# A change to a kernel

A Trainium2 kernel in Tile. Each change is traced through the code before it is run; then its result is given, and at the end why.

## The inputs

From the reference program:

~~~python
D_MODEL = 2048
BATCH = 1
SEQ = 512
DEPTH = 1
HEAD_DIM = 64
N_FOX_HEADS = 16
N_DIL_HEADS = 16
FOX_WIDTH = N_FOX_HEADS * HEAD_DIM
DIL_WIDTH = N_DIL_HEADS * HEAD_DIM
MIX_WIDTH = FOX_WIDTH + DIL_WIDTH
ROPE_THETA = 500000.0
ROPE_DIM = HEAD_DIM // 4
DILATED_PAIRS = ((128, 1), (512, 4), (2048, 16))
Q_BLOCK = 128
PEER_HEADS = 8
PEER_N_KEYS = 128
PEER_N_EXPERTS = PEER_N_KEYS * PEER_N_KEYS
PEER_KEY_DIM = 256
PEER_HALF = PEER_KEY_DIM // 2
PEER_TOPK = 16
PEER_TOKEN_BLOCK = 128
RMS_EPS = 1e-6
IN_COLS = 3 * FOX_WIDTH + N_FOX_HEADS + 3 * DIL_WIDTH
kernel_name = 'hybrid_fox_dilated_peer_block'
_drawn_inputs = setup_inputs
def setup_inputs(seed: int = 0) -> dict:
    key = jax.random.key(seed)
    ks = jax.random.split(key, 16)
    f32 = jnp.float32
    x = jax.random.normal(ks[0], (BATCH, SEQ, D_MODEL), f32)
    attn_norm_gain = 1.0 + 0.02 * jax.random.normal(ks[1], (DEPTH, D_MODEL), f32)
    w_in = jax.random.normal(ks[2], (DEPTH, D_MODEL, IN_COLS), f32) * D_MODEL ** -0.5
    forget_bias = jax.random.uniform(ks[3], (DEPTH, N_FOX_HEADS), f32, 1.0, 6.0)
    fox_out_gain = 1.0 + 0.02 * jax.random.normal(ks[4], (DEPTH, FOX_WIDTH), f32)
    dil_out_gain = 1.0 + 0.02 * jax.random.normal(ks[5], (DEPTH, DIL_WIDTH), f32)
    w_out = jax.random.normal(ks[6], (DEPTH, MIX_WIDTH, D_MODEL), f32) * MIX_WIDTH ** -0.5
    ffn_norm_gain = 1.0 + 0.02 * jax.random.normal(ks[7], (DEPTH, D_MODEL), f32)
    peer_query = jax.random.normal(ks[8], (DEPTH, D_MODEL, PEER_HEADS * PEER_KEY_DIM), f32) * D_MODEL ** -0.5
    peer_sub_keys = jax.random.normal(ks[9], (DEPTH, PEER_HEADS, 2, PEER_N_KEYS, PEER_HALF), f32) * PEER_HALF ** -0.5
    peer_down = jax.random.normal(ks[10], (DEPTH, PEER_N_EXPERTS, D_MODEL), f32) * D_MODEL ** -0.5
    peer_up = jax.random.normal(ks[11], (DEPTH, PEER_N_EXPERTS, D_MODEL), f32) * (PEER_HEADS * PEER_TOPK) ** -0.5
    final_norm_gain = 1.0 + 0.02 * jax.random.normal(ks[12], (D_MODEL,), f32)
    return {'x': x, 'attn_norm_gain': attn_norm_gain, 'w_in': w_in, 'forget_bias': forget_bias,
            'fox_out_gain': fox_out_gain, 'dil_out_gain': dil_out_gain, 'w_out': w_out,
            'ffn_norm_gain': ffn_norm_gain, 'peer_query': peer_query, 'peer_sub_keys': peer_sub_keys,
            'peer_down': peer_down, 'peer_up': peer_up, 'final_norm_gain': final_norm_gain}
def setup_inputs(seed=0):
    import zlib
    import numpy as np
    out = dict(_drawn_inputs(seed))
    spreads = {}
    factors = {'fox_out_gain': 17.021,
     'dil_out_gain': 16.622,
     'ffn_norm_gain': 32.107,
     'final_norm_gain': 8.471}
    for name, (base, spread) in spreads.items():
        noise = np.random.default_rng([zlib.crc32(name.encode()), seed]).standard_normal(out[name].shape)
        drawn = base * np.exp(spread * noise) if base else spread * noise
        out[name] = __import__('jax').numpy.asarray(drawn.astype(out[name].dtype))
    for name, factor in factors.items():
        out[name] = (out[name] * factor).astype(out[name].dtype)
    return out
~~~

## The kernel

This version passes the check below.

~~~python
from contextlib import ExitStack
import concourse.bass as bass
import concourse.tile as tile
from concourse import mybir
from concourse.masks import make_identity
from concourse._compat import with_exitstack
F32 = mybir.dt.float32
F32R = mybir.dt.float32r
I32 = mybir.dt.int32
U32 = mybir.dt.uint32
AF = mybir.ActivationFunctionType
ALU = mybir.AluOpType
AX = mybir.AxisListType
PSUM = bass.MemoryType.PSUM
DRAM = bass.MemoryType.DRAM
P = 128
S = 512
NB = S // P
D = 2048
NK = D // P
HD = 64
NH = 16
W = NH * HD
EPS = 1e-6
NEG = -3.0e38
PH = 8
TK = 16
HK = PH * TK
NE1 = 128
NEXP = NE1 * NE1
GC = 32
ND = 352
NDB = -(-ND // P)
NGC = ND // GC
NTC = S // GC
GB = NB - 1
NE = 32
EB = GB - 1
E0 = P - NE
ER = P // NE
EH = 128 // ER
HOLD = 10
SPILL = 18
PACE = mybir.DependencyInfo(mybir.DependencyClass.Sync, mybir.DependencyReason.SCHED_ONLY)
CAND = [(0, 1, 16), (1, 1, 8), (2, 1, 5), (3, 1, 4), (4, 1, 3), (5, 3, 2), (8, 8, 1)]
NCAND = sum(n * m for _, n, m in CAND)
@with_exitstack
def peer_block(ctx, tc, x, x_t, w_qk, w_v, w_fg, w_o, w_pq, sub_keys, down_t, down, up_t, up,
               gains, fox_bias, ffn_row, fin_row, cos_t, sin_t, dil_mask, fox_mask, out, dbg=None):
    nc = tc.nc
    dbg = dbg or {}
    V, A, PE, G, DMA = nc.vector, nc.scalar, nc.tensor, nc.gpsimd, nc.sync
    const = ctx.enter_context(tc.tile_pool(name="const", bufs=1))
    wts = ctx.enter_context(tc.tile_pool(name="wts", bufs=1))
    dram = ctx.enter_context(tc.tile_pool(name="scratch", bufs=1, space=DRAM))
    small = ctx.enter_context(tc.tile_pool(name="small", bufs=1))
    ident = const.tile([P, P], F32, name="ident")
    make_identity(nc, ident)
    gn = const.tile([P, 3 * NK], F32, name="gn")
    DMA.dma_start(gn, gains)
    mhalf = const.tile([P, NB], F32, name="mhalf")
    G.memset(mhalf, -0.5)
    ahead = []
    def fetch(src, pool):
        raw = pool.tile([P, 1024], F32, tag="raw", name="raw", bufs=3)
        DMA.dma_start(raw, src)
        return raw
    def load_split(src, lo_on=None, pool=None, bufs=2):
        pool = pool or wts
        raw = ahead.pop(0) if ahead else fetch(src, pool)
        if isinstance(raw, tuple):
            return raw
        hi = pool.tile([P, 1024], F32R, tag="hi", name="hi", bufs=bufs)
        lo = pool.tile([P, 1024], F32R, tag="lo", name="lo", bufs=bufs)
        A.activation(hi, raw, AF.Copy)
        (lo_on or V).tensor_tensor(lo, raw, hi.bitcast(F32), ALU.subtract)
        return hi, lo
    def mm3(ps, a, b, first, last):
        PE.matmul(ps, a[1], b[0], start=first, stop=False)
        PE.matmul(ps, a[0], b[1], start=False, stop=False)
        return PE.matmul(ps, a[0], b[0], start=False, stop=last)
    def rstd_of(ss, n, name, width=NB):
        m = small.tile([P, NB], F32, tag="ms", name=f"ms_{name}", bufs=2)
        V.tensor_scalar(m[:, :width], ss, 1.0 / n, EPS, ALU.mult, ALU.add)
        r = small.tile([P, NB], F32, tag="rstd", name=f"rstd_{name}", bufs=2)
        G.tensor_tensor(r[:, :width], m[:, :width], mhalf[:, :width], ALU.pow)
        return r
    def diag_of(r, t, name):
        d = small.tile([P, P], F32, tag="diag", name=f"diag_{name}{t}", bufs=4)
        V.tensor_scalar(d, ident, r[:, t:t + 1], None, ALU.mult)
        return d
    act = tc.tile_pool(name="act", bufs=1)
    act_p = act.__enter__()
    xn = [act_p.tile([P, NK, S], F32R, name=f"xn{i}") for i in range(2)]
    def split_gain(dst, k, ps, gain):
        A.activation(dst[0][:, k, :], ps, AF.Copy, scale=gain)
        V.scalar_tensor_tensor(dst[1][:, k, :], ps, gain, dst[0][:, k, :].bitcast(F32), ALU.mult, ALU.subtract)
    ps_cm = tc.tile_pool(name="ps_a", bufs=1, space=PSUM)
    psa = ps_cm.__enter__()
    def bank(tag, name):
        return psa.tile([P, S], F32, tag=tag, name=name, bufs={"mm": 4, "s": 3, "o": 1}[tag])
    wf = wts.tile([P, NK, NH], F32, tag="raw", name="wf", bufs=3)
    DMA.dma_start(wf, w_fg)
    def dil_bank(n, name):
        return bank("mm", name)
    def fox_bank(n, name):
        return bank(("s", "s", "s", "o")[n % 4], name)
    with tc.tile_pool(name="xin", bufs=1, side="right") as xp:
        ones = xp.tile([P, P], F32, name="ones")
        G.memset(ones, 1.0)
        rps = bank("s", "rps")
        for t in range(NB):
            xx = xp.tile([P, D], F32, tag="x", name=f"x{t}", bufs=4)
            DMA.dma_start(xx, x[t * P:(t + 1) * P])
            junk = xp.tile([P, D], F32, name="junk", bufs=1)
            ss = xp.tile([P, 1], F32, name=f"ss{t}")
            A.activation(junk, xx, AF.Square, accum_out=ss)
            dg = diag_of(rstd_of(ss, D, f"x{t}", 1), 0, f"x{t}")
            PE.matmul(rps[:, t * P:(t + 1) * P], ones, dg, start=True, stop=True)
        xt = []
        for q in range(4):
            xx = xp.tile([P, 4, S], F32, name=f"xt{q}")
            DMA.dma_start(xx, x_t[:, q * 4:(q + 1) * 4])
            xt.append(xx)
            if q < 2:
                ahead.append(fetch(w_v[0, q], wts))
        rb = xp.tile([P, S], F32, name="rb")
        A.copy(rb, rps)
        ahead.append(load_split(None))
        ahead.insert(0, ahead.pop())
        for k in range(NK):
            xx = xt[k // 4][:, k % 4]
            (G if k % 2 else V).tensor_tensor(xx, xx, rb, ALU.mult)
            A.activation(xn[0][:, k], xx, AF.Copy, scale=gn[:, k:k + 1])
            V.scalar_tensor_tensor(xn[1][:, k], xx, gn[:, k:k + 1], xn[0][:, k].bitcast(F32), ALU.mult, ALU.subtract)
    mix_cm = tc.tile_pool(name="mixed", bufs=1, side="right")
    mix_p = mix_cm.__enter__()
    mixed = mix_p.tile([P, NB, D], F32, name="mixed")
    aug_d = dram.tile([NH, 6, 2, S], F32, name="aug_d")
    with tc.tile_pool(name="heads", bufs=1, side="right") as hp_:
        v_all = hp_.tile([P, NB, 2 * NH, HD + 2], F32, name="v_all")
        G.memset(v_all[:, :, :, HD:], 1.0)
        cosf = hp_.tile([P, S], F32, name="cosf")
        sinf = hp_.tile([P, S], F32, name="sinf")
        dmask = hp_.tile([P, 2, S], F32, tag="mask", name="dmask")
        for tl, src in ((cosf, cos_t), (sinf, sin_t), (dmask, dil_mask)):
            A.dma_start(tl, src)
        fb = hp_.tile([NH, 1], F32, name="fb")
        A.dma_start(fb, fox_bias)
        with tc.tile_pool(name="gate", bufs=1, side="right") as gp:
            wfh = gp.tile([P, NK, NH], F32R, name="wfh")
            wfl = gp.tile([P, NK, NH], F32R, name="wfl")
            A.activation(wfh, wf, AF.Copy)
            V.tensor_tensor(wfl, wf, wfh.bitcast(F32), ALU.subtract)
            fps = bank("s", "fps")
            for k in range(NK):
                mm3(fps[:NH], (wfh[:, k], wfl[:, k]), (xn[0][:, k], xn[1][:, k]), k == 0, k == NK - 1)
            def gt(name, dt=F32):
                return gp.tile([NH, S], dt, name=name)
            f, na, e, u, w1, w2, c = (gt(n) for n in ("f", "na", "e", "u", "w1", "w2", "c"))
            V.tensor_scalar(f, fps[:NH], fb, None, ALU.add)
            V.scalar_tensor_tensor(na, f, -1.0, f, ALU.mult, ALU.min)
            A.activation(e, na, AF.Exp)
            V.tensor_scalar(u, e, 1.0, None, ALU.add)
            A.activation(w1, u, AF.Ln)
            V.scalar_tensor_tensor(w2, u, -1.0, e, ALU.add, ALU.subtract)
            V.reciprocal(na, u)
            V.tensor_tensor(w2, w2, na, ALU.mult)
            V.tensor_tensor(w1, w1, w2, ALU.subtract)
            V.tensor_scalar(f, f, 0.0, None, ALU.min)
            V.tensor_tensor(f, f, w1, ALU.subtract)
            V.memset(u, 1.0)
            V.tensor_tensor_scan(c, u, f, 0.0, ALU.mult, ALU.add)
            ch, cl, nch, ncl, one = (gt(n, F32R) for n in ("ch", "cl", "nch", "ncl", "one"))
            A.activation(ch, c, AF.Copy)
            V.tensor_tensor(cl, c, ch.bitcast(F32), ALU.subtract)
            A.activation(nch, ch.bitcast(F32), AF.Copy, scale=-1.0)
            V.tensor_scalar(ncl, cl.bitcast(F32), -1.0, None, ALU.mult)
            A.activation(one, u, AF.Copy)
            for r, row in enumerate(((one, ch), (one, cl), (nch, one), (ncl, one), (one, one), (one, one))):
                for j, tl in enumerate(row):
                    A.dma_start(aug_d[:, r, j, :], tl.bitcast(F32))
            for g in range(4):
                pv = [bank("mm", f"pv{g}{t}") for t in range(NB)]
                for pc in range(8):
                    hi, lo = load_split(w_v[g, pc])
                    for t in range(NB):
                        for kk in range(2):
                            k = pc * 2 + kk
                            sl = slice(kk * S, (kk + 1) * S)
                            mm3(pv[t], tuple(z[:, k, t * P:(t + 1) * P] for z in xn),
                                (hi[:, sl], lo[:, sl]), k == 0, k == NK - 1)
                for t in range(NB):
                    (V.tensor_copy if t % 2 else A.copy)(v_all[:, t, g * 8:(g + 1) * 8, :HD], pv[t].rearrange("p (h d) -> p h d", h=8))
        with tc.tile_pool(name="att", bufs=1, side="right") as ap:
            rt = ap.tile([P, S], F32, name="rt")
            G.memset(rt, 0.0)
            def project(c):
                ps = bank("mm", f"mm{c}")
                for half in range(2):
                    hi, lo = load_split(w_qk[c, :, half * 1024:(half + 1) * 1024])
                    for kk in range(8):
                        k = half * 8 + kk
                        sl = slice(kk * P, (kk + 1) * P)
                        mm3(ps, (hi[:, sl], lo[:, sl]), (xn[0][:, k], xn[1][:, k]), k == 0, k == NK - 1)
                return ps
            def head(qk, r, mask, live, vh, ocol, nm):
                ka, qa, kx, qx = (qk[:, j] for j in range(4))
                st = ap.tile([P, 2 * NB], F32, tag="st", name=f"st_{nm}", bufs=4)
                for i in range(NB):
                    n = (i + 1) * P
                    sp = bank("s", f"s_{nm}{i}")
                    PE.matmul(sp[:, :n], qa[:r, i * P:n], ka[:r, :n], start=True, stop=True)
                    V.tensor_tensor_reduce(out=sp[:, :n], in0=sp[:, :n], in1=mask[:, 0, S - n:], scale=1.0, scalar=NEG,
                                           op0=ALU.add, op1=ALU.max, accum_out=st[:, i:i + 1])
                mt = bank("s", f"m_{nm}")
                PE.transpose(mt[:NB, :P], st[:, 0:NB], ident)
                mr = ap.tile([NB, 2, P], F32R, tag="mr", name=f"mr_{nm}", bufs=1)
                A.activation(mr[:, 0], mt[:NB, :P], AF.Copy, scale=-1.0)
                V.scalar_tensor_tensor(mr[:, 1], mt[:NB, :P], -1.0, mr[:, 0].bitcast(F32), ALU.mult, ALU.subtract)
                for j in range(2):
                    DMA.dma_start(qa[r + j:r + j + 1].rearrange("o (b t) -> o b t", b=NB).bitcast(F32),
                                  mr[:, j].bitcast(F32))
                pts = []
                for kb in range(NB):
                    n = S - kb * P
                    ks = slice(kb * P, (kb + 1) * P)
                    sp = bank("s", f"w_{nm}{kb}")
                    PE.matmul(sp[:, :n], kx[:, ks], qx[:, kb * P:], start=True, stop=False)
                    PE.matmul(sp[:, :n], ka[:r + 2, ks], qa[:r + 2, kb * P:], start=False, stop=True)
                    w = min(n, live)
                    V.tensor_tensor(sp[:, :w], sp[:, :w], mask[:, 1, :w], ALU.add)
                    pt = ap.tile([P, n], F32, tag=f"pt{kb}", name=f"pt_{nm}{kb}", bufs=2)
                    A.activation(pt, sp[:, :n], AF.Exp)
                    pts.append(pt)
                op = bank("o", f"o_{nm}")[:, :NB * (HD + 2)].rearrange("p (b d) -> p b d", b=NB)
                for i in range(NB):
                    for kb in range(i + 1):
                        PE.matmul(op[:, i], pts[kb][:, (i - kb) * P:(i - kb + 1) * P], v_all[:, kb, vh],
                                  start=kb == 0, stop=kb == i)
                rd = st[:, NB:].unsqueeze(2)
                V.reciprocal(rd, op[:, :, HD:HD + 1])
                V.tensor_tensor(mixed[:, :, ocol:ocol + HD], op[:, :, :HD], rd.broadcast_to([P, NB, HD]), ALU.mult)
            mss = small.tile([P, 2, NB, 2], F32, name="mss")
            def squares(half):
                for t in range(NB):
                    for q in range(2):
                        src = mixed[:, t, half * W + q * S:half * W + (q + 1) * S]
                        junk = ap.tile([P, S], F32, tag="pt0", name="sqj", bufs=2)
                        if t % 2:
                            V.scalar_tensor_tensor(junk, src, 1.0, src, ALU.mult, ALU.mult,
                                                   accum_out=mss[:, half, t, q:q + 1])
                        else:
                            A.activation(junk, src, AF.Square, accum_out=mss[:, half, t, q:q + 1])
            mix_r = {}
            def mix_rows(half):
                ss = small.tile([P, NB], F32, name=f"gss{half}")
                V.tensor_reduce(ss, mss[:, half], AX.X, ALU.add)
                mix_r[half] = small.tile([P, NB], F32, name=f"mixr{half}")
                V.tensor_copy(mix_r[half], rstd_of(ss, W, f"g{half}"))
            def mix_transpose(half):
                for k in range(half * 8, half * 8 + 8):
                    ps = (dil_bank if half else fox_bank)(k, f"mt{k}")
                    for t in range(NB):
                        PE.transpose(ps[:, t * P:(t + 1) * P], mixed[:, t, k * P:(k + 1) * P], ident)
                    split_gain(mx, k, ps, gn[:, NK + k:NK + k + 1])
            for c in range(8):
                qks = [ap.tile([P, 4, S], F32R, tag="qk", name=f"qkd{2 * c + z}", bufs=3) for z in range(2)]
                for j in range(2):
                    ps = project(2 * c + j)
                    xr = ap.tile([P, S], F32, tag="xr", name=f"xr{c}{j}", bufs=1)
                    A.activation(xr, ps, AF.Copy, scale=0.125 if j == 0 else 1.0)
                    for b0 in (0, HD):
                        DMA.dma_start(rt[b0:b0 + 8], xr[b0 + 8:b0 + 16])
                        DMA.dma_start(rt[b0 + 8:b0 + 16], xr[b0:b0 + 8])
                    V.tensor_tensor(rt, rt, sinf, ALU.mult)
                    V.tensor_tensor(xr, xr, cosf, ALU.mult)
                    V.tensor_tensor(xr, xr, rt, ALU.add)
                    for z in range(2):
                        qk, src = qks[z], xr[z * HD:(z + 1) * HD]
                        top, bot = qk[:HD, 3 - j], qk[HD:, 3 - j]
                        A.activation(qk[:HD, 1 - j], src, AF.Copy)
                        A.activation(bot if j == 0 else top, src, AF.Copy)
                        if j == 0:
                            hi = (qk[:HD, 1], bot)[z]
                        else:
                            hi = (qk[:HD, 0], bot)[z]
                            if z:
                                A.activation(bot, src, AF.Copy)
                        V.tensor_tensor(top if j == 0 else bot, src, hi.bitcast(F32), ALU.subtract)
                for z in range(2):
                    DMA.dma_start(qks[z][HD:HD + 2, 0].bitcast(F32), aug_d[0, 4:6, 0])
                    head(qks[z], HD, dmask, S, NH + 2 * c + z, W + (2 * c + z) * HD, f"d{2 * c + z}")
            def out_project(g, half):
                po = [(dil_bank if half else fox_bank)(t, f"po{g}{half}{t}") for t in range(NB)]
                for pc in range(half * 4, half * 4 + 4):
                    hi, lo = load_split(w_o[g, pc])
                    for t in range(NB):
                        for kk in range(2):
                            k = pc * 2 + kk
                            sl = slice(kk * S, (kk + 1) * S)
                            mm3(po[t], tuple(z[:, k, t * P:(t + 1) * P] for z in mx), (hi[:, sl], lo[:, sl]),
                                k % 8 == 0, k % 8 == 7)
                return po
            fmask = hp_.tile([P, 2, S], F32, tag="mask", name="fmask")
            DMA.dma_start(fmask, fox_mask)
            squares(1)
            mix_rows(1)
            for c in range(8):
                qks = [ap.tile([P, 4, S], F32R, tag="qk", name=f"qkf{2 * c + z}", bufs=3) for z in range(2)]
                for z in range(2):
                    DMA.dma_start(qks[z][HD:HD + 6, 0:2].bitcast(F32), aug_d[2 * c + z])
                for j in range(2):
                    ps = project(16 + 2 * c + j)
                    sc = 0.125 if j == 0 else 1.0
                    for z in range(2):
                        src = ps[z * HD:(z + 1) * HD]
                        qk = qks[z]
                        top, bot = qk[:HD, 3 - j], qk[HD:, 3 - j]
                        A.activation(qk[:HD, 1 - j], src, AF.Copy, scale=sc)
                        A.activation(bot if j == 0 else top, src, AF.Copy, scale=sc)
                        V.scalar_tensor_tensor(top if j == 0 else bot, src, sc, qk[:HD, 1 - j].bitcast(F32),
                                               ALU.mult, ALU.subtract)
                if c == 7:
                    act.__exit__(None, None, None)
                    act = tc.tile_pool(name="act2", bufs=1)
                    mx_p = act.__enter__()
                    mx = [mx_p.tile([P, NK, S], F32R, name=f"mx{i}") for i in range(2)]
                for z in range(2):
                    head(qks[z], HD + 4, fmask, P, 2 * c + z, (2 * c + z) * HD, f"f{2 * c + z}")
            if "mixed" in dbg:
                DMA.dma_start(dbg["mixed"].rearrange("(t p) d -> p t d", p=P), mixed)
            mix_transpose(1)
            mix_transpose(0)
            po_dil = out_project(0, 1)
            squares(0)
            mix_rows(0)
    mix_cm.__exit__(None, None, None)
    h_d = dram.tile([S, D], F32, name="h_d")
    hn_d = dram.tile([NE + P, D], F32, name="hn_d")
    hpool_cm = tc.tile_pool(name="hpool", bufs=1, side="right")
    hpool = hpool_cm.__enter__()
    h = hpool.tile([P, NB, D], F32, name="h")
    hss = hpool.tile([P, NB, 4], F32, name="hss")
    with tc.tile_pool(name="res", bufs=1, side="right") as rp:
        for g in range(4):
            gs = slice(g * S, (g + 1) * S)
            xr = []
            for t in range(NB):
                xx = rp.tile([P, S], F32, tag="xres", name=f"xres{g}{t}", bufs=5)
                DMA.dma_start(xx, x[t * P:(t + 1) * P, gs])
                xr.append(xx)
            if g:
                po_dil = out_project(g, 1)
            po = out_project(g, 0)
            for t in range(NB):
                V.scalar_tensor_tensor(h[:, t, gs], po_dil[t], mix_r[1][:, t:t + 1], xr[t], ALU.mult, ALU.add)
            for t in range(NB):
                V.scalar_tensor_tensor(h[:, t, gs], po[t], mix_r[0][:, t:t + 1], h[:, t, gs], ALU.mult, ALU.add)
                junk = rp.tile([P, S], F32, tag="hjunk", name="hjunk", bufs=2)
                A.activation(junk, h[:, t, gs], AF.Square, accum_out=hss[:, t, g:g + 1])
                DMA.dma_start(h_d[t * P:(t + 1) * P, gs], h[:, t, gs])
    act.__exit__(None, None, None)
    ps_cm.__exit__(None, None, None)
    act = tc.tile_pool(name="act3", bufs=1)
    act_p = act.__enter__()
    ctx.callback(lambda: act.__exit__(None, None, None))
    hn = [act_p.tile([P, NTC, NK, GC], F32R, name=f"hn{i}") for i in range(2)]
    hsum = small.tile([P, NB], F32, name="hsum")
    hdiag, rlast = [], {}
    for t in range(NB):
        V.tensor_reduce(hsum[:, t:t + 1], hss[:, t], AX.X, ALU.add)
        r = rstd_of(hsum[:, t:t + 1], D, f"h{t}", 1)
        hdiag.append(diag_of(r, 0, f"h{t}"))
        if t >= EB:
            rlast[t] = small.tile([P, 1], F32, name=f"rlast{t}")
            V.tensor_copy(rlast[t], r[:, 0:1])
    psum = ctx.enter_context(tc.tile_pool(name="psum", bufs=1, space=PSUM))
    def aux(name):
        return psum.tile([P, S], F32, tag="aux", name=name, bufs=4)
    for k in range(NK):
        ps = aux(f"ht{k}")
        for t in range(NB):
            PE.matmul(ps[:, t * P:(t + 1) * P], h[:, t, k * P:(k + 1) * P], hdiag[t], start=True, stop=True)
        psr = ps.rearrange("p (c t) -> p c t", c=NTC)
        gain = gn[:, 2 * NK + k:2 * NK + k + 1]
        A.activation(hn[0][:, :, k], psr, AF.Copy, scale=gain)
        V.scalar_tensor_tensor(hn[1][:, :, k], psr, gain, hn[0][:, :, k].bitcast(F32), ALU.mult, ALU.subtract)
    with tc.tile_pool(name="rows", bufs=1, side="right") as rp:
        for q in range(2):
            cs = slice(q * 1024, (q + 1) * 1024)
            fr = rp.tile([P, 1024], F32, name="fr", bufs=2)
            DMA.dma_start(fr, ffn_row[:, cs].broadcast_to([P, 1024]))
            fe = rp.tile([P, 1024], F32, name="fe", bufs=2)
            V.scalar_tensor_tensor(fe[E0:], h[E0:, EB, cs], rlast[EB][E0:], fr[E0:], ALU.mult, ALU.mult)
            DMA.dma_start(hn_d[:NE, cs], fe[E0:])
            V.scalar_tensor_tensor(fr, h[:, GB, cs], rlast[GB], fr, ALU.mult, ALU.mult)
            DMA.dma_start(hn_d[NE:, cs], fr)
    if "h" in dbg:
        DMA.dma_start(dbg["h"].rearrange("(t p) d -> p t d", p=P), h)
    hpool_cm.__exit__(None, None, None)
    res = ctx.enter_context(tc.tile_pool(name="res2", bufs=1))
    top = res.tile([P, NB, PH, TK], F32, name="top")
    ex = res.tile([P, NB, PH, TK], F32, name="ex")
    gidx = res.tile([P, HK], I32, name="gidx")
    gidx_e = res.tile([P, EH], I32, name="gidx_e")
    gate_e = res.tile([P, EH], F32, name="gate_e")
    hid_d = dram.tile([SPILL, P, ND], F32, name="hid_d")
    hold_p = ctx.enter_context(tc.tile_pool(name="hold", bufs=HOLD))
    with tc.tile_pool(name="route", bufs=1, side="right") as rp:
        iota = rp.tile([P, NCAND], F32, name="iota_c")
        G.iota(iota, pattern=[[1, NCAND]], base=0, channel_multiplier=0, allow_small_or_imprecise_dtypes=True)
        sk = rp.tile([P, 2 * PH, NE1], F32, name="sk")
        DMA.dma_start(sk, sub_keys)
        def top16(vals, idx, src, width, nm):
            rest = rp.tile([P, width], F32, tag=f"rest{width}", name=f"rest_{nm}", bufs=3)
            V.max(vals[:, 0:8], src)
            V.match_replace(rest, vals[:, 0:8], src, NEG)
            V.max(vals[:, 8:16], rest)
            V.max_index(idx[:, 0:8], vals[:, 0:8], src)
            V.max_index(idx[:, 8:16], vals[:, 8:16], rest)
        def gate_exp(hh):
            t = top[:, :, hh]
            tmx = rp.tile([P, NB, 1], F32, name="tmx", bufs=2)
            V.tensor_copy(tmx, t[:, :, 0:1])
            V.tensor_tensor(t, t, tmx.broadcast_to([P, NB, TK]), ALU.subtract)
            A.activation(t, t, AF.Exp)
        for hh in range(PH):
            vals, idxf = [], []
            for half in range(2):
                hp = 2 * hh + half
                ps = aux(f"pq{hp}")
                for piece in range(2):
                    src = w_pq[hp, :, piece * 1024:(piece + 1) * 1024]
                    hi, lo = load_split(src, G, rp, 4) if hp else load_split(src)
                    for kk in range(8):
                        k = piece * 8 + kk
                        sl = slice(kk * P, (kk + 1) * P)
                        mm3(ps, (hi[:, sl], lo[:, sl]), (hn[0][:, :, k], hn[1][:, :, k]), k == 0, k == NK - 1)
                qt = rp.tile([P, S], F32, name="qt", bufs=2)
                A.copy(qt, ps)
                sc = aux(f"sc{hp}")
                for b in range(NB):
                    PE.matmul(sc[:, b * P:(b + 1) * P], qt[:, b * P:(b + 1) * P], sk[:, hp], start=True, stop=True)
                vv = rp.tile([P, NB, TK], F32, name="vv", bufs=4)
                ii = rp.tile([P, NB, TK], U32, name="ii", bufs=2)
                for b in range(NB):
                    top16(vv[:, b], ii[:, b], sc[:, b * P:(b + 1) * P], P, f"{hp}{b}")
                fi = rp.tile([P, NB, TK], F32, name="fi", bufs=4)
                V.tensor_scalar(fi, ii, 128.0 if half == 0 else 1.0, None, ALU.mult)
                vals.append(vv)
                idxf.append(fi)
            cand = rp.tile([P, NB, NCAND], F32, name="cand", bufs=2)
            cex = rp.tile([P, NB, NCAND], F32, name="cex", bufs=2)
            for dst, (a, b) in ((cand, vals), (cex, idxf)):
                o = 0
                for i, n, m in CAND:
                    dd = dst[:, :, o:o + n * m].rearrange("p b (n m) -> p b n m", n=n)
                    V.tensor_tensor(dd, a[:, :, i:i + n].unsqueeze(3).broadcast_to([P, NB, n, m]),
                                    b[:, :, 0:m].unsqueeze(2).broadcast_to([P, NB, n, m]), ALU.add)
                    o += n * m
            pos = rp.tile([P, NB, TK], U32, name="pos", bufs=2)
            for b in range(NB):
                top16(top[:, b, hh], pos[:, b], cand[:, b], NCAND, f"c{hh}{b}")
            posf = rp.tile([P, NB, TK], F32, name="posf", bufs=2)
            V.tensor_copy(posf, pos)
            for b in range(NB):
                oh = rp.tile([P, TK, NCAND], F32, name="oh", bufs=2)
                V.tensor_tensor(oh, iota.unsqueeze(1).broadcast_to([P, TK, NCAND]),
                                posf[:, b].unsqueeze(2).broadcast_to([P, TK, NCAND]), ALU.is_equal)
                (V if hh == PH - 1 or b % 2 else G).tensor_tensor(oh, oh, cex[:, b].unsqueeze(1).broadcast_to([P, TK, NCAND]), ALU.mult)
                V.tensor_reduce(ex[:, b, hh], oh, AX.X, ALU.add)
            if hh:
                gate_exp(hh - 1)
        gate_exp(PH - 1)
        den = rp.tile([P, NB, PH], F32, name="den")
        V.tensor_reduce(den, top, AX.X, ALU.add)
        V.reciprocal(den, den)
        V.tensor_tensor(top, top, den.unsqueeze(3).broadcast_to([P, NB, PH, TK]), ALU.mult)
        for dst, src in ((gidx_e, ex), (gate_e, top)):
            for r in range(ER):
                V.tensor_copy(dst[r * NE:(r + 1) * NE], src[E0:, EB].rearrange("p h k -> p (h k)")[:, r * EH:(r + 1) * EH])
        V.tensor_copy(gidx, ex[:, GB])
    if "ex" in dbg:
        DMA.dma_start(dbg["ex"], ex)
        DMA.dma_start(dbg["gate"], top)
    hold = [None] * NE1
    def down_tile(e, lo_on):
        ps = psum.tile([P, NGC, GC], F32, tag="dn", name=f"dn{e}", bufs=4)
        for piece in range(2):
            hi, lo = load_split(down_t[e, :, piece * 1024:(piece + 1) * 1024], lo_on[piece])
            for kk in range(8):
                k = piece * 8 + kk
                sl = slice(kk * P, (kk + 1) * P)
                mm3(ps, (hi[:, sl], lo[:, sl]), (hn[0][:, 0:NGC, k], hn[1][:, 0:NGC, k]), k == 0, k == NK - 1)
        hold[e] = hold_p.tile([P, ND], F32, tag="hold", name=f"hold{e}")
        A.activation(hold[e], ps.rearrange("p c t -> p (c t)"), AF.Gelu_apprx_tanh)
    g_d = dram.tile([NGC, P, NE1, GC], F32, name="g_d")
    with tc.tile_pool(name="gates", bufs=1, side="right") as gp:
        iota = gp.tile([P, P], F32, name="iota_e")
        G.iota(iota, pattern=[[1, P]], base=0, channel_multiplier=0, allow_small_or_imprecise_dtypes=True)
        exi = gp.tile([P, NDB, HK], I32, name="exi")
        tmp = gp.tile([P, NDB, HK], I32, name="exj")
        exv = ex.rearrange("p b h k -> p b (h k)")
        tpv = top.rearrange("p b h k -> p b (h k)")
        i1f = gp.tile([P, NDB, HK], F32, name="i1f")
        i2f = gp.tile([P, NDB, HK], F32, name="i2f")
        V.tensor_copy(exi, exv[:, 0:NDB])
        V.tensor_scalar(tmp, exi, 7, None, ALU.arith_shift_right)
        V.tensor_copy(i1f, tmp)
        V.tensor_scalar(tmp, exi, 127, None, ALU.bitwise_and)
        V.tensor_copy(i2f, tmp)
        i1t, i2t, gtt = (gp.tile([P, NDB, P], F32, name=n) for n in ("i1t", "i2t", "gtt"))
        for dst, src in ((i1t, i1f), (i2t, i2f), (gtt, tpv)):
            ps = aux("gt")
            for b in range(NDB):
                PE.transpose(ps[:, b * P:(b + 1) * P], src[:, b], ident)
            A.copy(dst, ps[:, :NDB * P].rearrange("p (b t) -> p b t", b=NDB))
        QT = 8
        iob = iota.unsqueeze(1).broadcast_to([P, QT, P])
        for ch in range(NGC):
            stg = gp.tile([P, NE1, GC], F32, name="stg", bufs=2)
            for q in range(GC // QT):
                t0 = ch * GC + q * QT
                b, o = divmod(t0, P)
                def col(t):
                    return t[:, b, o:o + QT].unsqueeze(2).broadcast_to([P, QT, P])
                o2 = gp.tile([P, QT, P], F32, name="o2", bufs=4)
                o1 = gp.tile([P, QT, P], F32, name="o1", bufs=4)
                V.tensor_tensor(o2, iob, col(i2t), ALU.is_equal)
                V.tensor_tensor(o1, iob, col(i1t), ALU.is_equal)
                if (ch * (GC // QT) + q) % 3:
                    G.tensor_tensor(o1, o1, col(gtt), ALU.mult)
                else:
                    for t in range(QT):
                        A.activation(o1[:, t], o1[:, t], AF.Copy, scale=gtt[:, b, o + t:o + t + 1])
                for qq in range(QT // 4):
                    ps = aux("gm")
                    for t in range(4):
                        PE.matmul(ps[:, t * P:(t + 1) * P], o2[:, qq * 4 + t], o1[:, qq * 4 + t], start=True, stop=True)
                    tt = q * QT + qq * 4
                    A.copy(stg[:, :, tt:tt + 4].rearrange("p i t -> p t i"), ps.rearrange("p (t i) -> p t i", t=4))
            DMA.dma_start(g_d[ch], stg)
    yp = ctx.enter_context(tc.tile_pool(name="yp", bufs=1, side="right"))
    yacc = yp.tile([P, NK, ND], F32, name="yacc")
    hng = {"e": yp.tile([P, D], F32, tag="hy", name="hng_e")}
    for r in range(ER):
        DMA.dma_start(hng["e"][r * NE:(r + 1) * NE], hn_d[:NE])
    with tc.tile_pool(name="exp", bufs=1, side="right") as xp:
        sel = xp.tile([P, NE], F32, name="sel")
        V.tensor_copy(sel, ident[:, 0:NE])
        for r in range(1, ER):
            V.tensor_tensor(sel, sel, ident[:, r * NE:(r + 1) * NE], ALU.add)
        steps = [(w, part, j) for part, n in (("e", EH), ("g", HK)) for w in (down, up) for j in range(n)]
        lists = {"e": (gidx_e, gate_e), "g": (gidx, top.rearrange("p b h k -> p b (h k)")[:, GB])}
        dots = {p: xp.tile([P, n], F32, name=f"dots_{p}") for p, n in (("e", EH), ("g", HK))}
        coef = {p: xp.tile([P, n], F32, name=f"coef_{p}") for p, n in (("e", EH), ("g", HK))}
        yg = {}
        gstep = [0]
        def gather_step(after):
            n = gstep[0]
            gstep[0] += 1
            if n >= len(steps):
                return
            table, part, j = steps[n]
            ix, gate = lists[part]
            last = j == ix.shape[1] - 1
            if part == "g" and n and steps[n - 1][1] == "e":
                hng["g"] = yp.tile([P, D], F32, tag="hy", name="hng_g")
                DMA.dma_start(hng["g"], hn_d[NE:])
            rows = xp.tile([P, D], F32, tag="rows", name=f"rows{n}", bufs=3)
            ld = G.indirect_dma_start(out=rows, out_offset=None, in_=table,
                                 in_offset=bass.IndirectOffsetOnAxis(ap=ix[:, j:j + 1], axis=0))
            tc.add_manual_dep(ld.ins, after.ins.name, PACE, reason="pace")
            if table is down:
                V.scalar_tensor_tensor(rows, rows, 1.0, hng[part], ALU.mult, ALU.mult, accum_out=dots[part][:, j:j + 1])
                if last:
                    A.activation(coef[part], dots[part], AF.Gelu_apprx_tanh)
                    V.tensor_tensor(coef[part], coef[part], gate, ALU.mult)
            elif j == 0:
                yg[part] = yp.tile([P, D], F32, tag="hy", name=f"yg_{part}")
                V.tensor_scalar(yg[part], rows, coef[part][:, j:j + 1], None, ALU.mult)
            else:
                V.scalar_tensor_tensor(yg[part], rows, coef[part][:, j:j + 1], yg[part], ALU.mult, ALU.add)
            if table is up and last:
                fin_part(part)
        fss = {b: xp.tile([P, 4], F32, name=f"fss{b}") for b in (*range(NDB), "e", "g")}
        fin = {}
        def fin_square(src, b, q):
            junk = xp.tile([P, S], F32, tag="gt", name="fjunk", bufs=1)
            n = src.shape[0]
            A.activation(junk[:n], src, AF.Square, accum_out=fss[b][:n, q:q + 1])
        def fin_load():
            for b in range(NDB):
                n = min(P, ND - b * P)
                for half in range(2):
                    tag = ("raw", "raw", "raw", "hi", "hi", "lo")[b * 2 + half]
                    t = wts.tile([P, 1024], F32, tag=tag, name=f"hf{b}{half}", bufs=3 if tag == "raw" else 2)
                    DMA.dma_start(t[:n], h_d[b * P:b * P + n, half * 1024:(half + 1) * 1024])
                    fin[b, half] = t
            fin["row"] = xp.tile([P, D], F32, tag="rows", name="frow", bufs=3)
            DMA.dma_start(fin["row"], fin_row.broadcast_to([P, D]))
        def fin_part(part):
            r0, n = (GB * P, P) if part == "g" else (ND, NE)
            t = xp.tile([P, D], F32, tag="rows", name=f"hf_{part}", bufs=3)
            DMA.dma_start(t[:n], h_d[r0:r0 + n])
            row = xp.tile([P, D], F32, tag="rows", name=f"frow_{part}", bufs=3)
            DMA.dma_start(row[:n], fin_row.broadcast_to([n, D]))
            for q in range(4):
                cs = slice(q * S, (q + 1) * S)
                y = yg[part][:, cs]
                if part == "e":
                    y = aux(f"ye{q}")[:n]
                    PE.matmul(y, sel, yg[part][:, cs], start=True, stop=True)
                V.tensor_tensor(t[:n, cs], t[:n, cs], y, ALU.add)
                fin_square(t[:n, cs], part, q)
                V.tensor_tensor(t[:n, cs], t[:n, cs], row[:n, cs], ALU.mult)
            for half in range(2):
                fin[part, half] = t[:, half * 1024:(half + 1) * 1024]
            fin_rows(part, r0, n)
        def fin_quarter(q):
            cs = slice((q % 2) * S, (q % 2 + 1) * S)
            for b in range(NDB):
                n = min(P, ND - b * P)
                ps = aux(f"yt{q}{b}")[:n]
                for c in range(4):
                    PE.transpose(ps[:, c * P:(c + 1) * P], yacc[:, q * 4 + c, b * P:b * P + n], ident)
                t = fin[b, q // 2][:n, cs]
                V.tensor_tensor(t, t, ps, ALU.add)
                fin_square(t, b, q)
                V.tensor_tensor(t, t, fin["row"][:n, q * S:(q + 1) * S], ALU.mult)
                if q == 3:
                    fin_rows(b, b * P, n)
        def fin_rows(b, r0, n):
            ssum = xp.tile([P, 1], F32, name="fsum", bufs=2)
            V.tensor_reduce(ssum[:n], fss[b][:n], AX.X, ALU.add)
            m = xp.tile([P, 1], F32, name="fm", bufs=2)
            V.tensor_scalar(m[:n], ssum[:n], 1.0 / D, EPS, ALU.mult, ALU.add)
            r = xp.tile([P, 1], F32, name="fr", bufs=2)
            G.tensor_tensor(r[:n], m[:n], mhalf[:n, 0:1], ALU.pow)
            for half in range(2):
                cs = slice(half * 1024, (half + 1) * 1024)
                t = fin[b, half][:n]
                if half:
                    V.tensor_scalar(t, t, r[:n, 0:1], None, ALU.mult)
                else:
                    A.activation(t, t, AF.Copy, scale=r[:n, 0:1])
                DMA.dma_start(out[r0:r0 + n, cs], t)
        for e in range(NE1 - SPILL, NE1):
            down_tile(e, (G, G))
            DMA.dma_start(hid_d[e - (NE1 - SPILL)], hold[e])
        for e in range(HOLD):
            down_tile(e, (G, G))
        NG = 4
        pslot = 0
        for g in range(NE1 // NG):
            gt = xp.tile([P, NGC, NG, GC], F32, name="gt", bufs=1)
            DMA.dma_start(gt, g_d[:, :, g * NG:(g + 1) * NG, :].rearrange("c p e t -> p c e t"))
            pp = []
            for j in range(NG):
                e = g * NG + j
                hv = hold[e].rearrange("p (c t) -> p c t", c=NGC)
                V.tensor_tensor(hv, hv, gt[:, :, j, :], ALU.mult)
                ph, pl = (z[:, NGC:].rearrange("p c k t -> p (c k t)")[:, pslot * ND:(pslot + 1) * ND] for z in hn)
                pslot = (pslot + 1) % 7
                A.activation(ph, hold[e], AF.Copy)
                V.tensor_tensor(pl, hold[e], ph.bitcast(F32), ALU.subtract)
                pp.append((ph, pl))
            for dc in range(8):
                raw = xp.tile([P, NG, 256], F32, tag="uraw", name="uraw", bufs=3)
                DMA.dma_start(raw, up_t[g, dc])
                uh = xp.tile([P, NG, 256], F32R, tag="uhi", name="uhi", bufs=2)
                ul = xp.tile([P, NG, 256], F32R, tag="ulo", name="ulo", bufs=2)
                A.activation(uh, raw, AF.Copy)
                V.tensor_tensor(ul, raw, uh.bitcast(F32), ALU.subtract)
                for half in range(2):
                    c = dc * 2 + half
                    ps = aux("up")
                    sl = slice(half * P, (half + 1) * P)
                    for j in range(NG):
                        mm = mm3(ps[:, :ND], (uh[:, j, sl], ul[:, j, sl]), pp[j], j == 0, j == NG - 1)
                    if g == 0:
                        V.tensor_copy(yacc[:, c], ps[:, :ND])
                    else:
                        V.tensor_tensor(yacc[:, c], yacc[:, c], ps[:, :ND], ALU.add)
                if dc % 2:
                    e = HOLD + g * NG + dc // 2
                    if e < NE1 - SPILL:
                        down_tile(e, (V, G))
                    elif e < NE1:
                        hold[e] = hold_p.tile([P, ND], F32, tag="hold", name=f"hold{e}")
                        DMA.dma_start(hold[e], hid_d[e - (NE1 - SPILL)])
                for _ in range(1 + (dc % 2 == 0) if HOLD + g * NG < NE1 - SPILL else 1):
                    gather_step(mm)
                if g == NE1 // NG - 2 and dc == 0:
                    fin_load()
                if g == NE1 // NG - 1 and dc % 2:
                    fin_quarter(dc // 2)
def _arrays(inputs):
    import numpy as np
    def a(name):
        return np.asarray(inputs[name])
    w_in = a("w_in")[0]
    fq, fk, fv, fg, dq, dk, dv = np.split(w_in, [W, 2 * W, 3 * W, 3 * W + NH, 4 * W + NH, 5 * W + NH], axis=1)
    def stationary(w):
        return w.reshape(NK, P, -1, P).transpose(2, 1, 0, 3).reshape(-1, P, D)
    def moving(w):
        return w.reshape(8, 2, P, -1, S).transpose(3, 0, 2, 1, 4).reshape(-1, 8, P, 1024)
    def pairs(q, k):
        return np.stack([stationary(q), stationary(k)], axis=1).reshape(-1, P, D)
    pos = np.arange(S, dtype=np.float32)
    inv = (np.float32(500000.0) ** (-np.arange(0, 16, 2, dtype=np.float32) / np.float32(16.0))).astype(np.float32)
    ang = (pos[None, :] * inv[:, None]).astype(np.float32)
    cos_t = np.ones((P, S), np.float32)
    sin_t = np.zeros((P, S), np.float32)
    for b0 in (0, HD):
        cos_t[b0:b0 + 8] = cos_t[b0 + 8:b0 + 16] = np.cos(ang)
        sin_t[b0:b0 + 8] = -np.sin(ang)
        sin_t[b0 + 8:b0 + 16] = np.sin(ang)
    qd = np.arange(P)[:, None] + (S - P) - np.arange(S)[None, :]
    d = np.stack([qd, np.arange(S)[None, :] - np.arange(P)[:, None]], axis=1)
    mult = (d <= 128) * 1.0 + (d % 4 == 0) + (d % 16 == 0)
    live = (d >= 0) & (mult > 0)
    dil_mask = np.where(live, np.log(np.maximum(mult, 1.0)), -1.0e30).astype(np.float32)
    fox_mask = np.where(d >= 0, 0.0, -1.0e30).astype(np.float32)
    gains = np.concatenate([a("attn_norm_gain")[0], a("fox_out_gain")[0], a("dil_out_gain")[0], a("ffn_norm_gain")[0]])
    return {
        "x": a("x")[0],
        "x_t": a("x")[0].reshape(S, NK, P).transpose(2, 1, 0),
        "w_qk": np.concatenate([pairs(dq, dk), pairs(fq, fk)]),
        "w_v": np.concatenate([moving(fv), moving(dv)]),
        "w_fg": fg.reshape(NK, P, NH).transpose(1, 0, 2),
        "w_o": moving(a("w_out")[0]),
        "w_pq": stationary(a("peer_query")[0]),
        "sub_keys": a("peer_sub_keys")[0].reshape(2 * PH, NE1, P).transpose(2, 0, 1),
        "down_t": a("peer_down")[0].reshape(NE1, NE1, NK, P).transpose(0, 3, 2, 1).reshape(NE1, P, D),
        "down": a("peer_down")[0],
        "up_t": a("peer_up")[0].reshape(NE1 // 4, 4, NE1, 8, 256).transpose(0, 3, 2, 1, 4),
        "up": a("peer_up")[0],
        "gains": gains.reshape(3 * NK, P).T,
        "fox_bias": a("forget_bias").reshape(NH, 1),
        "ffn_row": a("ffn_norm_gain").reshape(1, D),
        "fin_row": a("final_norm_gain").reshape(1, D),
        "cos_t": cos_t, "sin_t": sin_t, "dil_mask": dil_mask, "fox_mask": fox_mask,
    }
def kernel(**inputs):
    import numpy as np
    import concourse.bacc as bacc
    from concourse.bass_utils import run_bass_kernel_spmd
    arrays = {f"in_{k}": np.ascontiguousarray(v) for k, v in _arrays(inputs).items()}
    nc = bacc.Bacc("TRN2", target_bir_lowering=False, num_devices=1)
    args = {k[3:]: nc.dram_tensor(k, v.shape, mybir.dt.from_np(v.dtype), kind="ExternalInput").ap()
            for k, v in arrays.items()}
    out = nc.dram_tensor("out_0", (S, D), F32, kind="ExternalOutput").ap()
    with tile.TileContext(nc) as tc:
        peer_block(tc, out=out, **args)
    r = run_bass_kernel_spmd(nc, [arrays], core_ids=[0])
    return r.results[0]["out_0"].reshape(1, S, D)
~~~

## The check

Each version is built for the chip and then run in the instruction-level simulator with its race detector on. The run must end, and the outputs must be finite and agree with the reference within bounds. A version can fail by a data race, a semaphore race, a deadlock, NaN or inf, wrong values, a read of memory that it has not written, or a refusal by the build. The simulator fills memory that was never written with NaN and refuses most reads of bytes that still belong to an earlier tile. Tile gives a tile its slot at its first write; tiles of one tag take their slots in the order in which the code first writes them, while other ready work may be reordered; a deadlock over slots is found when the kernel is built.

## Change 1, to the kernel above

~~~diff
--- before.py
+++ after.py
@@ -29,18 +29,20 @@
 NE1 = 128
 NEXP = NE1 * NE1
 GC = 32
-ND = 352
+ND = 320
 NDB = -(-ND // P)
 NGC = ND // GC
 NTC = S // GC
 GB = NB - 1
-NE = 32
+NE = 64
 EB = GB - 1
 E0 = P - NE
 ER = P // NE
 EH = 128 // ER
 HOLD = 10
 SPILL = 18
+NG = 8
+PRE = 50
 PACE = mybir.DependencyInfo(mybir.DependencyClass.Sync, mybir.DependencyReason.SCHED_ONLY)
 CAND = [(0, 1, 16), (1, 1, 8), (2, 1, 5), (3, 1, 4), (4, 1, 3), (5, 3, 2), (8, 8, 1)]
 NCAND = sum(n * m for _, n, m in CAND)
@@ -571,7 +573,8 @@
             rows = xp.tile([P, D], F32, tag="rows", name=f"rows{n}", bufs=3)
             ld = G.indirect_dma_start(out=rows, out_offset=None, in_=table,
                                  in_offset=bass.IndirectOffsetOnAxis(ap=ix[:, j:j + 1], axis=0))
-            tc.add_manual_dep(ld.ins, after.ins.name, PACE, reason="pace")
+            if after is not None:
+                tc.add_manual_dep(ld.ins, after.ins.name, PACE, reason="pace")
             if table is down:
                 V.scalar_tensor_tensor(rows, rows, 1.0, hng[part], ALU.mult, ALU.mult, accum_out=dots[part][:, j:j + 1])
                 if last:
@@ -650,9 +653,11 @@
             down_tile(e, (G, G))
             DMA.dma_start(hid_d[e - (NE1 - SPILL)], hold[e])
         for e in range(HOLD):
-            down_tile(e, (G, G))
-        NG = 4
-        pslot = 0
+            down_tile(e, (V, G))
+            for _ in range(PRE // HOLD):
+                gather_step(None)
+        pslot, npslot = 0, (NTC - NGC) * NK * GC // ND
+        due = 0.0
         for g in range(NE1 // NG):
             gt = xp.tile([P, NGC, NG, GC], F32, name="gt", bufs=1)
             DMA.dma_start(gt, g_d[:, :, g * NG:(g + 1) * NG, :].rearrange("c p e t -> p c e t"))
@@ -662,40 +667,39 @@
                 hv = hold[e].rearrange("p (c t) -> p c t", c=NGC)
                 V.tensor_tensor(hv, hv, gt[:, :, j, :], ALU.mult)
                 ph, pl = (z[:, NGC:].rearrange("p c k t -> p (c k t)")[:, pslot * ND:(pslot + 1) * ND] for z in hn)
-                pslot = (pslot + 1) % 7
+                pslot = (pslot + 1) % npslot
                 A.activation(ph, hold[e], AF.Copy)
                 V.tensor_tensor(pl, hold[e], ph.bitcast(F32), ALU.subtract)
                 pp.append((ph, pl))
-            for dc in range(8):
-                raw = xp.tile([P, NG, 256], F32, tag="uraw", name="uraw", bufs=3)
-                DMA.dma_start(raw, up_t[g, dc])
-                uh = xp.tile([P, NG, 256], F32R, tag="uhi", name="uhi", bufs=2)
-                ul = xp.tile([P, NG, 256], F32R, tag="ulo", name="ulo", bufs=2)
+            for c in range(NK):
+                raw = xp.tile([P, NG, P], F32, tag="uraw", name="uraw", bufs=3)
+                DMA.dma_start(raw, up_t[g, c])
+                uh = xp.tile([P, NG, P], F32R, tag="uhi", name="uhi", bufs=2)
+                ul = xp.tile([P, NG, P], F32R, tag="ulo", name="ulo", bufs=2)
                 A.activation(uh, raw, AF.Copy)
                 V.tensor_tensor(ul, raw, uh.bitcast(F32), ALU.subtract)
-                for half in range(2):
-                    c = dc * 2 + half
-                    ps = aux("up")
-                    sl = slice(half * P, (half + 1) * P)
-                    for j in range(NG):
-                        mm = mm3(ps[:, :ND], (uh[:, j, sl], ul[:, j, sl]), pp[j], j == 0, j == NG - 1)
-                    if g == 0:
-                        V.tensor_copy(yacc[:, c], ps[:, :ND])
+                ps = aux("up")
+                for j in range(NG):
+                    mm = mm3(ps[:, :ND], (uh[:, j], ul[:, j]), pp[j], j == 0, j == NG - 1)
+                if g == 0:
+                    V.tensor_copy(yacc[:, c], ps[:, :ND])
+                else:
+                    V.tensor_tensor(yacc[:, c], yacc[:, c], ps[:, :ND], ALU.add)
+                e = HOLD + g * NG + c // 2
+                if c % 2 and e < NE1:
+                    if e < NE1 - SPILL:
+                        down_tile(e, (V, V))
                     else:
-                        V.tensor_tensor(yacc[:, c], yacc[:, c], ps[:, :ND], ALU.add)
-                if dc % 2:
-                    e = HOLD + g * NG + dc // 2
-                    if e < NE1 - SPILL:
-                        down_tile(e, (V, G))
-                    elif e < NE1:
                         hold[e] = hold_p.tile([P, ND], F32, tag="hold", name=f"hold{e}")
                         DMA.dma_start(hold[e], hid_d[e - (NE1 - SPILL)])
-                for _ in range(1 + (dc % 2 == 0) if HOLD + g * NG < NE1 - SPILL else 1):
+                due += 1.5 if e < NE1 - SPILL else 0.75
+                while due >= 1:
                     gather_step(mm)
-                if g == NE1 // NG - 2 and dc == 0:
+                    due -= 1
+                if g == NE1 // NG - 2 and c == 4:
                     fin_load()
-                if g == NE1 // NG - 1 and dc % 2:
-                    fin_quarter(dc // 2)
+                if g == NE1 // NG - 1 and c % 4 == 3:
+                    fin_quarter(c // 4)
 def _arrays(inputs):
     import numpy as np
     def a(name):
@@ -735,7 +739,7 @@
         "sub_keys": a("peer_sub_keys")[0].reshape(2 * PH, NE1, P).transpose(2, 0, 1),
         "down_t": a("peer_down")[0].reshape(NE1, NE1, NK, P).transpose(0, 3, 2, 1).reshape(NE1, P, D),
         "down": a("peer_down")[0],
-        "up_t": a("peer_up")[0].reshape(NE1 // 4, 4, NE1, 8, 256).transpose(0, 3, 2, 1, 4),
+        "up_t": a("peer_up")[0].reshape(NE1 // NG, NG, NE1, NK, P).transpose(0, 3, 2, 1, 4),
         "up": a("peer_up")[0],
         "gains": gains.reshape(3 * NK, P).T,
         "fox_bias": a("forget_bias").reshape(NH, 1),
~~~

### Trace

1. The hunks in order.
- Constants: `ND` 352→320, `NE` 32→64, new `NG = 8` and `PRE = 50`. Derived: NDB=3, NGC=10, NTC=16, EB=2, E0=64, ER=2, EH=64. Touched: `hold`, `yacc`, `hid_d`, `g_d`, `gidx_e`, `gate_e`, `sel`, the `dn` bank views, the spare part of `hn`.
- `gather_step`: the manual dependency is skipped when `after` is None.
- Pre-loop: `down_tile(e, (V, G))`, five unpaced gathers after each; `npslot` and `due` appear.
- Main loop: 16 groups of 8 experts, 16 single-column steps each. Tags `uraw`, `uhi`, `ulo`, `gt`, `aux`; fractional gather pacing; `fin_load` and `fin_quarter` moved.
- `_arrays`: `up_t` gets a new layout.

2. Token split. Dense tokens are 0..319, part "e" is block 2 partitions 64..127 (tokens 320..383), and part "g" is 384..511. `r0, n = (GB * P, P) if part == "g" else (ND, NE)` gives 384/128 and 320/64. Dense block 2 has `n = min(P, ND - b * P)` = 64. All 512 rows are written once.

3. Part "e" lists. For r=0,1, `dst[r * NE:(r + 1) * NE]` receives `[64, 64]` from `src[E0:, EB]`, columns r*64..r*64+63. Partition r*64+i therefore holds token i with half of its 128 experts. `hng["e"]` is loaded at rows 0..63 and 64..127 from `hn_d[:NE]`. `sel` is ident[:,0:64] + ident[:,64:128], so `PE.matmul(y, sel, ...)` adds both halves into `[64, 512]`, one bank. `dots_e`, `coef_e` and `gate_e` are all 64 wide. The writer of `hn_d[:NE]` uses `fe[E0:]`, `h[E0:, EB]`, `rlast[EB][E0:]` and `fr[E0:]`, all starting at partition 64, so the two SBUF inputs share a quadrant, as the Trainium skill's VectorE page asks.

4. Down tiles. `ps` is `[P, 10, 32]` = 320 fp32 = 1280 B, inside one 2 KiB bank. The moving operand `hn[0][:, 0:NGC, k]` is `[128, 10, 32]`. The gates build covers ch 0..9, tokens 0..319, b up to 2, inside `NDB` = 3.

5. Do the spare slots in `hn` fit? `(NTC - NGC) * NK * GC // ND` = 3072 // 320 = 9; the last slot ends at 2880, within 3072. The old constant 7 agrees: 2560 // 352 = 7. One group holds 8 slots at once, so none is overwritten inside a group. Group 0 takes 0..7; group 1 takes 8, 0..6, where slot 0 must await group 0's matmuls at c=15, emitted earlier and not dependent on group 1. Dense readers use chunks 0..9, so no live down operand is overwritten.

6. Hold slots, with 10 buffers and 8 consumed per group. Group 0 starts with holds 0..9, multiplies and splits 0..7, then makes 10..17 at odd c with `e = HOLD + g * NG + c // 2`. Live count returns to 10. Group 12 makes 106..109 by `down_tile` at c=1,3,5,7 and reloads 110..113. Group 14 reloads 122..127 and skips 128 and 129. Group 15 uses 120..127, all present. No new hold waits on a release that comes after it in the code.

7. Layout of `up_t`. The reshape is (16, 8, 128, 16, 128) and the transpose gives [g, c, i2, j, d]; `up_t[g, c]` is `[128, 8, 128]`, matching `raw`. Expert g*8+j is the row of `down_t` that produced `hold[e]`. `uh[:, j]` is 128 contiguous columns, the moving operand is 320 wide, and the chain has j==0 start and j==7 stop in a fresh `aux` bank. `yacc[:, c]` is copied at g=0 and added later. `mm` is set before its use in the same c.

8. Gather count. Steps total 2*64 + 2*128 = 384. `PRE // HOLD` = 5, times 10 = 50, all "e" down rows (64 of them). The 1.5 rate holds while 10+8g+c//2 < 110: groups 0..11 and c<8 of group 12, that is 200 trips, 300 gathers. The remaining 56 trips add 42. The total is 392 ≥ 384, so no row is missed; extras return early. The final step comes when 0.75k ≥ 34, k=46, hence trip 246: g=15, c=5.

9. Gathers now run past `fin_load` (g=14, c=4), which takes one of three `rows` slots for `frow` until `fin_quarter(3)`. The old schedule finished 320 steps in group 27 of 32, before `fin_load`. Can the tail starve? Slots come from a free pool, so later gathers rotate through the other two. At the last step `fin_part("g")` needs `hf_g` and `frow_g`: one slot was freed after step 382's V instruction, the other after step 383's. Neither waits on `frow`. This closes.

10. Tag `hy` has one buffer: `hng_e`, `yg_e`, `hng_g`, `yg_g` in that order. Each is last read before the next first write: `fin_part("e")` in step 127 reads `yg_e` ahead of `hng_g` at step 128. Tag `gt`, also one buffer, is read only at a group's start; every `fjunk` follows those reads, and group 15's comes after its `gt`.

11. `fin_load` takes three `raw`, two `hi`, one `lo`. The last `down_tile` is e=109 in group 12, so those slots drain by g=14. `fin_quarter` at c=3,7,11,15 reads yacc columns c-3..c, added in that group already. Each transpose for b=2 takes `[128, 64]` into `[64, 128]`.

12. The unpaced gathers: writers of `gidx_e` and `hng["e"]` come earlier in the code, and `rows` has three slots, so `V.scalar_tensor_tensor` gates each reuse. Dropping the PACE edge removes only a wait used for pacing; data edges remain. `down_tile(e, (V, V))` is an SBUF-only subtract, legal on VectorE.

13. SBUF in the expert phase, bytes per partition: const 736; wts 12288+8192+8192 = 28672; small about 2464; hn 65536; res2 2048+2048+512+256+256 = 5120; hold 12800; yp 20480+8192 = 28672. exp: sel 256, dots 768, coef 768, rows 24576, gt 10240, fss 160, uraw 12288, uhi and ulo 16384, statistics 192 = 65632. Total 209632. The Trainium skill's SBUF page gives 224 − 16, about 208 KiB (about 212,800 B), leaving about 3,200. It fits; `gt` grew 4608 while `yacc` and `hold` gave back 3328. Earlier phases shrink with `hold`, and route adds only 256 in `gidx_e` and `gate_e`.

14. Weighing: every reindexing agrees and all 384 gathers run. The riskiest new access is the `rows` gather after `frow` is taken; it closes on free-pool allocation and the two slots released by the V instruction reading each row. The narrow memory margin is second. The forecast is a pass.

Verdict before the run: it passes the check (chance of passing: 87 in 100).

### Result

The version passed the check. It also gave the right result on a Trainium2 chip.

## Why change 1 passed

A near version produced NaN or inf:

~~~text
output 0 (1, 512, 2048): relative error nan (under 2e-2 is asked for); farthest at (0, 384, 0): nan for -8.15207576751709; 262144 of 1048576 elements are not finite
~~~

From that version to this one:

~~~diff
--- before.py
+++ after.py
@@ -43,5 +43,5 @@
 SPILL = 18
 NG = 8
-PRE = 48
+PRE = 50
 PACE = mybir.DependencyInfo(mybir.DependencyClass.Sync, mybir.DependencyReason.SCHED_ONLY)
 CAND = [(0, 1, 16), (1, 1, 8), (2, 1, 5), (3, 1, 4), (4, 1, 3), (5, 3, 2), (8, 8, 1)]
~~~

The place that could most easily break is the number of `gather_step` calls, because `fin_part("g")` runs only at the last step. `steps` holds 2·64 + 2·128 = 384 entries. In the main loop, `due += 1.5 if e < NE1 - SPILL else 0.75` covers 200 trips at 1.5 and 56 at 0.75, giving 300 + 42 = 342 calls. `for _ in range(PRE // HOLD)` adds 50 // 10 = 5 calls for each of ten experts, so 392 in all. The eight extra calls return at `if n >= len(steps):`.

In the near version 48 // 10 floors to 4, so 40 + 342 = 382 calls. Steps 382 and 383 never run, and `if table is up and last:` never becomes true for part "g". `out[384:512]` is never stored. The message fits exactly: the farthest point is at row 384, and 128 · 2048 = 262144 elements are not finite, the unwritten memory that the check fills with NaN.

The rule comes from the code's integer division, call count and final-step condition; the check's NaN fill makes the missing rows visible.

The trace in hindsight. Step 8 decided the case: 50 + 342 = 392 calls against 384 steps, with the last step at trip 246, `c=5` of group 15. The recount agrees. Step 2's range 384/128 for part "g" is exactly what the near version left unwritten.

The pass settles the doubts of steps 9 and 13: the `rows` slots taken by `frow`, and the 209632 B total against about 208 KiB. Step 9 assumed free-slot allocation for `rows` but counted the two needed slots correctly. The trace ranked that risk above the call count, although step 8 had already closed the count. It did not remark that `PRE // HOLD` drops a remainder; for 50 nothing is lost.

To carry over. When work is paced by call counts spread over loops, add up the calls after integer division and fractional rates, and compare them with the list's length, especially where the last entry triggers the output store.
